# A change to a kernel

A Trainium2 kernel in Tile. Each change is traced through the code before it is run; then its result is given, and at the end why.

## The inputs

From the reference program:

~~~python
D_MODEL = 2048
BATCH = 1
SEQ = 256
DEPTH = 2
N_A_LAYERS = DEPTH // 2
N_B_LAYERS = DEPTH - N_A_LAYERS
MEM_LEN = 256
MEM_HEADS = 4
MEM_HEAD_DIM = 128
MEM_WIDTH = MEM_HEADS * MEM_HEAD_DIM
MIX_WIDTH = D_MODEL
POOL_WIDTH = MIX_WIDTH - MEM_WIDTH
POOL_WINDOWS = (2, 4, 8, 16)
N_POOL_GROUPS = len(POOL_WINDOWS)
POOL_GROUP = POOL_WIDTH // N_POOL_GROUPS
DIFF_HEAD_DIM = 64
DIFF_V_DIM = 2 * DIFF_HEAD_DIM
DIFF_HEADS = POOL_WIDTH // DIFF_V_DIM
DIFF_QK_WIDTH = DIFF_HEADS * DIFF_HEAD_DIM
DIFF_V_WIDTH = DIFF_HEADS * DIFF_V_DIM
KV_WIDTH = 2 * DIFF_QK_WIDTH + DIFF_V_WIDTH
ROPE_THETA = 500000.0
ROPE_DIM = DIFF_HEAD_DIM // 4
D_FF = 4 * D_MODEL
Q_BLOCK = 128
EPS = 1e-6
NEG_INF = -1e30
kernel_name = 'yoco_pool_diffattn_memory_hybrid'
_drawn_inputs = setup_inputs
def setup_inputs(seed: int = 0) -> dict:
    key = jax.random.key(seed)
    ks = jax.random.split(key, 20)
    f32 = jnp.float32
    def nrm(k, shape, scale):
        return jax.random.normal(k, shape, f32) * scale
    def gain(k, shape, noise=0.02):
        return 1.0 + noise * jax.random.normal(k, shape, f32)
    return {
        'x': nrm(ks[0], (BATCH, SEQ, D_MODEL), 1.0),
        'mem': nrm(ks[1], (BATCH, MEM_LEN, D_MODEL), 1.0),
        'mix_norm': gain(ks[2], (DEPTH, D_MODEL)),
        'w_in': nrm(ks[3], (DEPTH, D_MODEL, MIX_WIDTH), D_MODEL ** -0.5),
        'w_out': nrm(ks[4], (DEPTH, MIX_WIDTH, D_MODEL), 0.5 * MIX_WIDTH ** -0.5),
        'mem_norm': gain(ks[5], (DEPTH, D_MODEL)),
        'w_mem_kv': nrm(ks[6], (DEPTH, D_MODEL, 2 * MEM_WIDTH), D_MODEL ** -0.5),
        'mem_q_norm': gain(ks[7], (DEPTH, MEM_HEAD_DIM)),
        'mem_k_norm': gain(ks[8], (DEPTH, MEM_HEAD_DIM)),
        'ffn_norm': gain(ks[9], (DEPTH, D_MODEL)),
        'w_ff1': nrm(ks[10], (DEPTH, D_MODEL, D_FF), D_MODEL ** -0.5),
        'w_ff2': nrm(ks[11], (DEPTH, D_FF, D_MODEL), 0.5 * D_FF ** -0.5),
        'pool_w': nrm(ks[12], (N_A_LAYERS, N_POOL_GROUPS, POOL_GROUP, POOL_GROUP), POOL_GROUP ** -0.5),
        'pool_scale': gain(ks[13], (N_A_LAYERS, POOL_WIDTH), 0.1),
        'kv_norm': gain(ks[14], (D_MODEL,)),
        'w_kv': nrm(ks[15], (D_MODEL, KV_WIDTH), D_MODEL ** -0.5),
        'k_norm': gain(ks[16], (DIFF_HEAD_DIM,)),
        'q_norm': gain(ks[17], (N_B_LAYERS, DIFF_HEAD_DIM)),
        'diff_lambda': nrm(ks[18], (N_B_LAYERS, 4, DIFF_HEAD_DIM), 0.1),
        'subln_norm': gain(ks[19], (N_B_LAYERS, DIFF_V_DIM)),
    }
def setup_inputs(seed=0):
    import zlib
    import numpy as np
    out = dict(_drawn_inputs(seed))
    spreads = {}
    factors = {'mix_norm': 6.318,
     'mem_norm': 8.0,
     'mem_q_norm': 8.0,
     'mem_k_norm': 8.0,
     'ffn_norm': 3.539,
     'kv_norm': 8.0,
     'k_norm': 8.0,
     'q_norm': 8.0,
     'subln_norm': 8.0}
    for name, (base, spread) in spreads.items():
        noise = np.random.default_rng([zlib.crc32(name.encode()), seed]).standard_normal(out[name].shape)
        drawn = base * np.exp(spread * noise) if base else spread * noise
        out[name] = __import__('jax').numpy.asarray(drawn.astype(out[name].dtype))
    for name, factor in factors.items():
        out[name] = (out[name] * factor).astype(out[name].dtype)
    return out
~~~

## The kernel

This version passes the check below. Parts that the changes do not touch are left out, as marked.

~~~python
import math
from contextlib import ExitStack
import numpy as np
import concourse.bass as bass
import concourse.tile as tile
from concourse import mybir
from concourse._compat import with_exitstack
F32 = mybir.dt.float32
F32R = mybir.dt.float32r
BF16 = mybir.dt.bfloat16
AF = mybir.ActivationFunctionType
ALU = mybir.AluOpType
AX = mybir.AxisListType
PSUM = bass.MemoryType.PSUM
P = 128
T = 256
NK = 16
HEADS = 12
EPS = 1e-6
LAM_INIT = 0.8 - 0.6 * math.exp(-0.3)
NH = 725
NBLK = 5800
SLOTS, AHEAD, LOADS, KOFF, RAWS = 6, 3, 3, 2, 4
LAG = 4
DOWN = 36
CN = 0.5 ** (1.0 / 3.0)
LNC = math.log(CN)
G_MIX, G_MEM, G_FFN, G_KV = 0, 32, 64, 96
G_PS, G_MQ, G_MK, G_QN, G_KN, G_SUB = 112, 124, 126, 128, 129, 130
G_QR, G_KR = 131, 163
NPAR = 195
C_ID, C_MASK, C_COS, C_SIN, C_INV = 0, 128, 256, 288, 320
NCST = 336
NLAM = 256
WIN = (2, 4, 8, 16)
class Nothing:
    def _same(self, *a, **k):
        return self
    __call__ = __getattr__ = __getitem__ = __enter__ = _same
    __add__ = __radd__ = __sub__ = __rsub__ = __mul__ = __rmul__ = __floordiv__ = __neg__ = _same
    def __exit__(self, *a):
        return False
class Plan:
    def __init__(self):
        self.entries = []
        self.npos = 0
        self.jobs = []
        self.slabs = []
        self.whole = set()
    def close(self):
# ... lines 51 to 63 left out
        for p in prep:
# ... lines 65 to 70 left out
            self.need[p] = len(self.loads) - 1
        rows = sorted(self.loads, key=lambda r: r[0] == "N" and 8 * r[1] + 8 > self.npos)
        self.row = {r: h for h, r in enumerate(rows)}
        of = {}
# ... lines 75 to 79 left out
        for r in rows:
            self.order += of[r[1]] if r[0] == "N" else self.slabs[r[1]][r[2]]
class Feed:
    def __init__(self, tc, wst, wpool, rows, plan, dry):
        self.tc, self.nc, self.wst, self.wpool, self.rows = tc, tc.nc, wst, wpool, rows
# ... lines 85 to 88 left out
        self.raw = {}
        self.split = {}
        self.rows_whole = False
        self.extra = None
        if not dry:
            self.hi = wpool.tile([P, SLOTS * 512], F32R, name="hi_ring")
            self.lo = wpool.tile([P, SLOTS * 512], F32R, name="lo_ring")
            self.busy = [False] * (SLOTS + 2)
            self.at = 0
    def load(self, upto):
        while self.lp < min(upto, len(self.plan.loads)):
# ... lines 100 to 102 left out
            if r[0] == "N":
                n = min(1024, (self.plan.npos - 8 * r[1]) * P)
                t = self.wpool.tile([P, 1024], F32, tag="raw", bufs=RAWS, name=f"raw{h}")
            else:
                t = self.rows.tile([P, 1024], F32, tag="rows", bufs=3, name=f"slab{h}")
            step = 512 if self.lp == 0 else 1024
            for c in range(0, n, step):
                m = min(step, n - c)
# ... lines 111 to 113 left out
    def _slots(self, n):
        total = SLOTS + 2 if self.extra else SLOTS
        a = self.at
        if a < SLOTS < a + n:
# ... lines 118 to 120 left out
        if any(self.busy[a : a + n]):
            return None
        for i in range(a, a + n):
            self.busy[i] = True
        self.at = a + n
        return a
    def _split(self, job, src, n):
        a = self._slots(n)
        if a is None:
            return False
        if a < SLOTS:
            hi, lo = self.hi[:, a * 512 : (a + n) * 512], self.lo[:, a * 512 : (a + n) * 512]
        else:
            c = (a - SLOTS) * 512
            hi, lo = (self.extra[:, b + c : b + c + n * 512] for b in (0, 1024))
        cast = self.nc.scalar.copy(hi, src)
        if self.pp < 2:
            self.tc.keep_in_program_order(cast)
# ... lines 139 to 172 left out
    def fill(self, job):
        i = self.plan.where[job]
        while self.pp < min(i + 1 + AHEAD, len(self.plan.prep)):
            if not self._prepare(self.plan.prep[self.pp]):
                assert self.pp > i
                break
            self.pp += 1
    def free(self, job):
        for i in self.split.pop(job)[2]:
            self.busy[i] = False
    def skip(self, what):
        if self.dry:
            self.plan.entries.append(what)
        self.pos += what[4]
# ... lines 187 to 204 left out
    def block(self, what):
        hi, lo = self.quad(what)
        s = slice(self.pos % 4 * P, self.pos % 4 * P + P)
        return hi[:, s], lo[:, s]
    def used(self, n=1):
        self.pos += n
        if self.dry:
            self.plan.npos = self.pos
        elif (self.pos - 1) // 8 in self.plan.whole:
            if self.pos % 8 == 0:
                self.free(("R", self.pos // 8 - 1))
        elif self.pos % 4 == 0:
            self.free(("N", self.pos // 4 - 1))
    def slab(self, rows):
        if self.dry:
            self.plan.slabs.append(rows)
        self.slab_no += 1
        return self.slab_no - 1
    def job(self, n, j):
        job = ("S", n, j)
        if self.dry:
            self.plan.jobs.append(job)
            return Nothing(), Nothing()
        self.fill(job)
        return self.split[job][:2]
    def job_used(self, n, j):
        if not self.dry:
            self.free(("S", n, j))
# ... lines 233 to 252 left out
def trunk(ctx: ExitStack, tc: tile.TileContext, *args):
    plan = Plan()
    none = Nothing()
    program(none, none, plan, True, *[none] * len(args))
    plan.close()
    program(ctx, tc, plan, False, *args)
    return plan.order
def program(ctx, tc, plan, dry, xT, memT, par, lam, cst, wst, yT):
    nc = tc.nc
    cp = ctx.enter_context(tc.tile_pool(name="cp", bufs=1))
    sp = ctx.enter_context(tc.tile_pool(name="sp", bufs=1))
    wp = ctx.enter_context(tc.tile_pool(name="wp", bufs=1))
    tp = ctx.enter_context(tc.tile_pool(name="tp", bufs=1))
    vp = ctx.enter_context(tc.tile_pool(name="vp", bufs=1))
    pp = ctx.enter_context(tc.tile_pool(name="pp", bufs=1, space=PSUM))
# ... lines 268 to 272 left out
    def at(d, fn, rank=0):
        pend.setdefault(now[0] + d, []).append((rank, fn))
    def tick():
        now[0] += 1
        for _, fn in sorted(pend.pop(now[0], []), key=lambda r: r[0]):
            fn()
    def flush():
        while pend:
            tick()
    def vt(name):
        return vp.tile([P, T], F32, tag="v", bufs=6, name=name)
    def bk(tag, name, shape=(P, 512)):
        return pp.tile(list(shape), F32, tag=tag, bufs=1, name=name)
    turnm = [0]
    def mmt(name):
        turnm[0] += 1
        return bk(f"m{(turnm[0] - 1) % 3}", name)
    def stt(out, a, s, b, op0, op1, **kw):
        nc.vector.scalar_tensor_tensor(out=out, in0=a, scalar=s, in1=b, op0=op0, op1=op1, **kw)
    param = cp.tile([P, NPAR], F32, name="param")
    const = cp.tile([P, NCST - P], F32, name="const")
    memraw = sp.tile([P, NK, T], F32, tag="S1", name="memraw")
    resid = sp.tile([P, NK, T], F32, name="resid")
    gmem = cp.tile([P, NK], F32, name="gmem")
    nc.scalar.dma_start(gmem, par[:, G_MEM : G_MEM + NK])
    def load_mem(k, n):
        nc.sync.dma_start(memraw[:, k : k + n, :], memT[:, k : k + n, :])
    def load_x(k, n):
        nc.sync.dma_start(resid[:, k : k + n, :], xT[:, k : k + n, :])
# ... lines 302 to 314 left out
    load_mem(5, 2)
    ident = const[:, C_ID : C_ID + P]
    ones_d = cp.tile([P, P], F32, name="ones_d")
    ones_h = cp.tile([P, 2], F32, name="ones_h")
    eps = cp.tile([P, 1], F32, name="eps")
    lnc = cp.tile([P, 1], F32, name="lnc")
    nc.vector.memset(ones_d, 1.0 / 2048)
    ones_r = cp.tile([P, P], F32R, name="ones_r")
# ... lines 323 to 326 left out
    warm = pp.tile([P, P], F32, tag="st", bufs=1, name="warm")
    for _ in range(9):
        nc.tensor.matmul(warm, ones_d, ones_d, start=True, stop=True)
    def gcol(c):
        return param[:, c : c + 1]
    def rsqrt(out, mean):
        l = vt("rs_l")
        nc.scalar.activation(l, mean, AF.Ln, bias=eps)
        h = vt("rs_h")
        nc.scalar.activation(h, l, AF.Exp, bias=lnc, scale=-0.5)
        t = vt("rs_t")
        nc.scalar.activation(t, h, AF.Square)
        t2 = vt("rs_t2")
        stt(t2, mean, EPS, t, ALU.add, ALU.mult)
        stt(out, t2, 3.0 * CN * CN, h, ALU.subtract, ALU.mult, reverse0=True)
    def rough(lns, n):
        w = [cp.tile([P, 16], F32, tag="w8", bufs=8, name="rc")[:, :n] for _ in range(2)]
        for c, v, kw in lns:
            nc.scalar.activation(w[0][:, c], v, AF.Ln, **kw)
        nc.scalar.activation(w[1], w[0], AF.Exp, bias=lnc, scale=-0.5)
        return w[1]
    def rsqrt_cols(out, v, h=None):
        n = v.shape[-1]
        if h is None:
            h = rough([(slice(0, n), v, {})], n)
        w = [cp.tile([P, 16], F32, tag="w8", bufs=8, name="rc")[:, :n] for _ in range(2)]
        nc.vector.tensor_mul(w[0], h, h)
        nc.vector.tensor_mul(w[1], w[0], v)
        stt(out, w[1], 3.0 * CN * CN, h, ALU.subtract, ALU.mult, reverse0=True)
    def stat(name):
        return pp.tile([P, T], F32, tag="st", bufs=1, name=name)
    def split_gain(dst, src, g):
        nc.scalar.activation(dst[:, 0:T], src, AF.Copy, scale=g)
        stt(dst[:, T : 2 * T], src, g, dst[:, 0:T].bitcast(F32), ALU.mult, ALU.subtract)
    def split_plain(dst, src):
        nc.scalar.copy(dst[:, 0:T], src)
        nc.vector.tensor_sub(dst[:, T : 2 * T], src, dst[:, 0:T].bitcast(F32))
    def a_part(ps, w, l, n, ks, xs, first=True, last=True):
        ks = list(ks)
        i = 0
        while i < len(ks):
            two = []
            for k in ks[i : i + (1 if feed.pos % 2 else 2)]:
                two.append((i, k, *feed.block((w, l, k, n, 1))))
                feed.used()
# ... lines 372 to 381 left out
    def c_tile(ps, w, l, n, ks, xs):
        for i, k in enumerate(ks):
            hi, lo = feed.block((w, l, k, n, 1))
            nc.tensor.matmul(ps[:, 0:T], hi, xs[:, k, 0:T], start=i == 0, stop=False)
            nc.tensor.matmul(ps[:, 0:T], hi, xs[:, k, T : 2 * T], start=False, stop=False)
            nc.tensor.matmul(ps[:, 0:T], lo, xs[:, k, 0:T], start=False, stop=i == len(ks) - 1)
            feed.used()
            if feed.pos % 4 == 0:
                tick()
    def wide_step(ps, what, xs, k, i=None, w_first=False):
        i = k if i is None else i
        hi, lo = feed.quad(what)
        xh, xl = ([xs[:, k, o + t * P : o + t * P + P] for t in range(2)] for o in (0, T))
        steps = [(t, j) for t in range(2) for j in range(3)]
        if w_first:
            steps.sort(key=lambda s: s[1] == 2)
        for t, j in steps:
            a, b = ((xh[t], hi), (xl[t], hi), (xh[t], lo))[j]
# ... lines 400 to 404 left out
    def b_tile(ps, w, l, c, xs, ks=range(NK)):
        for i, k in enumerate(ks):
            wide_step(ps, (w, l, k, c, 4), xs, k, i)
    def rstd_from(name):
        st = stat("st_" + name)
        parts = tp.tile([P, 2, T], F32R, tag="rowsq", bufs=1, name="parts")
        split_plain(parts.rearrange("p a t -> p (a t)"), acc[name])
        for i in range(2):
            nc.tensor.matmul(st, ones_r, parts[:, i, :], start=i == 0, stop=i == 1)
        r = vp.tile([P, T], F32, tag="r_" + name, name="r_" + name)
        rsqrt(r, st)
        return r
    def columns(name):
        st = stat("tc_" + name)
        for i in range(2):
            nc.tensor.matmul(
                st[:, 2 * i : 2 * i + 2], acc[name][:, i * P : i * P + P], ones_d[:, 0:2],
                start=True, stop=True,
            )
        v = cp.tile([P, 2], F32, tag="m2", bufs=12, name="cv")
        nc.vector.tensor_scalar_add(v, st[:, 0:4].rearrange("p (a b) -> p a b", b=2)[:, :, 0], EPS)
        col = cp.tile([P, 2], F32, tag="c_" + name, name="c_" + name)
        rsqrt_cols(col, v)
        col2 = cp.tile([P, 2], F32, tag="d_" + name, name="d_" + name)
        nc.vector.tensor_mul(col2, col, col)
        return col, col2
    def key_rows(ps, cols, d):
        n = 512 // d
        raw = tp.tile([P, 2, 512], F32, tag="rows", bufs=3, name="krow")
        v = vp.tile([P, 2, n], F32, tag="w16", bufs=6, name="kv")
        for t in range(2):
            nc.scalar.activation(raw[:, t, :], ps[t], AF.Copy, scale=cols[0][:, t : t + 1])
            sq = tp.tile([P, 512], F32, tag="rowsq", bufs=1, name="ksq")
# ... lines 438 to 443 left out
        y = vp.tile([P, 2 * n], F32, tag="w16", bufs=6, name="ky")
# ... lines 445 to 448 left out
            nc.vector.tensor_mul(rows, rows, yb)
        return raw
    def query_rows(ps, cols, d):
        raw = tp.tile([P, 2, 512], F32, tag="rows", bufs=3, name="qrow")
        n = 512 // d
        v = vp.tile([P, 2 * n], F32, tag="w16", bufs=6, name="qv")
        for t in range(2):
            nc.scalar.copy(raw[:, t, :], ps[t])
            sq = tp.tile([P, 512], F32, tag="rowsq", bufs=1, name="qsq")
            nc.scalar.activation(sq, raw[:, t, :], AF.Square, scale=d ** -0.5)
            nc.vector.tensor_reduce(
                out=v[:, n * t : n * t + n], in_=sq.rearrange("p (h d) -> p h d", d=d),
                axis=AX.X, op=ALU.add,
            )
            nc.vector.tensor_scalar(
                out=v[:, n * t : n * t + n], in0=v[:, n * t : n * t + n],
                scalar1=cols[1][:, t : t + 1], scalar2=EPS, op0=ALU.mult, op1=ALU.add,
            )
        return raw, v
    def query_scale(v, cols):
        n = v.shape[-1] // 2
        y = vp.tile([P, 2 * n], F32, tag="y16", bufs=3, name="qy")
        rsqrt_cols(y, v)
        for t in range(2):
            nc.vector.tensor_scalar_mul(
                y[:, n * t : n * t + n], y[:, n * t : n * t + n], cols[0][:, t : t + 1]
            )
        return y
    def rope(raw, tabs):
        rows = raw.rearrange("p t (h d) -> p t h d", d=64)
        c, s = (x.rearrange("p (t d) -> p t d", t=2).unsqueeze(2) for x in tabs)
        a = cp.tile([P, 2, 8, 16], F32, tag="rope_a", bufs=1, name="ra")
        b = vp.tile([P, 2, 8, 16], F32, tag="rope_b", bufs=1, name="rb")
        nc.vector.tensor_mul(a, rows[:, :, :, 0:16], c.to_broadcast([P, 2, 8, 16]))
        nc.vector.tensor_mul(
            b[:, :, :, 0:8], rows[:, :, :, 8:16], s[:, :, :, 0:8].to_broadcast([P, 2, 8, 8])
        )
        nc.vector.tensor_mul(
            b[:, :, :, 8:16], rows[:, :, :, 0:8], s[:, :, :, 8:16].to_broadcast([P, 2, 8, 8])
        )
        nc.vector.tensor_add(rows[:, :, :, 0:16], a, b)
    def rope_tables(g, name):
        tabs = []
        for i, c in enumerate((C_COS, C_SIN)):
            t = cp.tile([P, 32], F32, name=f"{name}{i}")
            gb = param[:, g + 16 * i : g + 16 * i + 16].unsqueeze(1).to_broadcast([P, 2, 16])
            nc.vector.tensor_mul(
                t.rearrange("p (a b) -> p a b", a=2),
                const[:, c - P : c - P + 32].rearrange("p (a b) -> p a b", a=2), gb,
            )
            tabs.append(t)
        return tabs
    def turned(raw, i, tag):
        t4 = bk(tag, "tr", (P, 2, T))
        for c in range(2):
            for t in range(2):
                nc.tensor.transpose(
                    t4[:, c, t * P : t * P + P], raw[:, t, (i + c) * P : (i + c) * P + P], ident
                )
        return t4
    def turn_rows(raw, i, dst, g, tag=None):
        nc.scalar.activation(dst, turned(raw, i, tag or ("o" if i else "t")), AF.Copy, scale=g)
    held = {}
    def mem_query(src, gq, cols):
        q = vt("mq")
        sq = vt("mq_sq")
        nc.scalar.activation(sq, src, AF.Square)
        nc.scalar.activation(q, src, AF.Copy, scale=gq)
        y = cp.tile([P, 2], F32, tag="m2", bufs=12, name="mq_y")
        def stats():
            st = held["t"][:, 384:388]
            for t in range(2):
                nc.tensor.matmul(
                    st[:, 2 * t : 2 * t + 2], sq[:, t * P : t * P + P], ones_h,
                    start=True, stop=True,
                )
            v2 = cp.tile([P, 2], F32, tag="m2", bufs=12, name="mq_v")
            nc.vector.tensor_mul(v2, st.rearrange("p (a b) -> p a b", b=2)[:, :, 0], cols[1])
            nc.vector.tensor_scalar_add(v2, v2, EPS)
            def scale():
                rsqrt_cols(y, v2)
                nc.vector.tensor_mul(y, y, cols[0])
            at(1, scale)
        at(2, stats, 2)
        return q, y
    def mem_head(q, y, k, v, e, pT, out, lag, tag):
        def scores():
            s = bk(tag, "ms", (P, 2, T))
            for t in range(2):
                nc.tensor.matmul(s[:, t, :], q[:, t * P : t * P + P], k, start=True, stop=True)
            m = cp.tile([P, 2], F32, tag="m2", bufs=12, name="mm_max")
            nc.vector.tensor_reduce(out=m, in_=s, axis=AX.X, op=ALU.max, negate=True)
            nc.vector.tensor_mul(m, m, y)
            z = cp.tile([P, 2], F32, tag="m2", bufs=12, name="mm_sum")
            for t in range(2):
                nc.scalar.activation(
                    e[:, t, :], s[:, t, :], AF.Exp, bias=m[:, t : t + 1], scale=y[:, t : t + 1],
                    accum_out=z[:, t : t + 1],
                )
            def norm():
                zr = cp.tile([P, 2], F32, tag="m2", bufs=12, name="mm_rec")
                nc.vector.reciprocal(zr, z)
                for t in range(2):
                    nc.vector.tensor_scalar_mul(e[:, t, :], e[:, t, :], zr[:, t : t + 1])
            at(2, norm)
        def turn():
            t4 = bk("t", "mt", (P, 2, T))
            for mb in range(2):
                for t in range(2):
                    nc.tensor.transpose(
                        t4[:, mb, t * P : t * P + P], e[:, t, mb * P : mb * P + P], ident
                    )
            nc.scalar.copy(pT, t4)
        def pv():
            o = bk("o", "mo", (P, T))
            for mb in range(2):
                nc.tensor.matmul(o, v(mb), pT[:, mb, :], start=mb == 0, stop=mb == 1)
            nc.scalar.copy(out[:, 0:T], o)
            nc.vector.tensor_sub(out[:, T : 2 * T], o, out[:, 0:T].bitcast(F32))
        at(lag, scores, 3)
        at(lag + 4, turn, 2)
        at(lag + 8, pv, 1)
    def mem_gain(l):
        g = cp.tile([P, 1], F32, tag=f"mqg{l}", name=f"mqg{l}")
        nc.vector.tensor_scalar_mul(g, gcol(G_MQ + l), 128.0 ** -0.5)
        return g
    def add_square(key, src, first, act=False):
        if first:
            acc[key] = vp.tile([P, T], F32, tag="acc", bufs=1, name="acc")
            nc.gpsimd.tensor_mul(acc[key], src, src)
            return
        sq = vt("psq")
        if act:
            nc.scalar.activation(sq, src, AF.Square)
        else:
            nc.gpsimd.tensor_mul(sq, src, src)
        nc.gpsimd.tensor_add(acc[key], acc[key], sq)
    def later_square(n):
        if n == 0:
            acc["x"] = vp.tile([P, T], F32, tag="acc", bufs=1, name="acc")
            nc.scalar.activation(acc["x"], resid[:, 0, :], AF.Square)
            return
        sq = vt("later")
        nc.scalar.activation(sq, resid[:, n, :], AF.Square)
        nc.vector.tensor_add(acc["x"], acc["x"], sq)
    def resid_add(ps, n):
        nc.vector.tensor_add(resid[:, n, :], resid[:, n, :], ps[:, 0:T])
        nc.vector.tensor_add(resid[:, n, :], resid[:, n, :], ps[:, T : 2 * T])
    def resid_done(n, splits, square=True):
        for dst, g in splits:
            split_gain(dst[:, n, :], resid[:, n, :], gcol(g + n))
        if square:
            add_square("x", resid[:, n, :], n == 0)
    def ffn(l, xs, tags, done):
        ZS, SS = 22, 5
        za = sp.tile([P, NK, 512], F32R, tag=tags[0], name=f"za{l}")
        zb = sp.tile([P, NK, 512], F32R, tag=tags[1], name=f"zb{l}")
        room = sp.tile([P, 4096], F32, tag="big", name=f"room{l}")
        feed.extra = None if dry else sp.tile([P, 2048], F32R, tag="half", name=f"slot{l}")
# ... lines 608 to 616 left out
        def zs(j, n=1):
            s = j % ZS
            t, s = (za, s) if s < NK else (zb, s - NK)
            return t[:, s : s + n, :]
        def z(j):
            return zs(j)[:, 0, :]
        def sit(i):
            s = ZS - NK + 2 * (i % SS)
            return zb[:, s : s + 2, :].rearrange("p a c -> p (a c)")
        def both(i):
            return pairs[i % 3].rearrange("p (a c) -> p a c", a=2)
        def convert(i, late):
# ... lines 629 to 631 left out
            a11, a21, s3, s4, a12, a22, _, s2 = (part[:, c, :] for c in range(8))
            sums = pairs[i % 3].rearrange("p (a c) -> p a c", a=2)[:, :, T : 2 * T]
            def add():
                nc.vector.tensor_add(u, u, v)
            def relu():
                stt(u, u, 0.0, r[0].unsqueeze(1).to_broadcast([P, 2, T]), ALU.max, ALU.mult)
            def square():
                nc.scalar.activation(u, u, AF.Square)
            def high():
                assert dry or (2 * i < ZS or downs[0] >= 8 * ((2 * i + 1 - ZS) // NK + 1)), i
                nc.scalar.copy(zs(2 * i, 2)[:, :, 0:T], u)
            def low():
                whole[0] = 2 * i + 2
                zz = zs(2 * i, 2)
                nc.vector.tensor_sub(zz[:, :, T : 2 * T], u, zz[:, :, 0:T].bitcast(F32))
            def combine():
                nc.vector.tensor_sub(s3, a21, a11)
                nc.vector.tensor_add(
                    part[:, 6:8, :], a22.unsqueeze(1).to_broadcast([P, 2, P]), part[:, 1:3, :]
                )
                nc.vector.tensor_sub(s4, a12, s2)
            def sums_high():
                assert dry or ran[0] > i - SS, i
                nc.scalar.copy(sit(i)[:, 0:512].rearrange("p (a c) -> p a c", a=2), sums)
            def sums_low():
                h, l = (sit(i)[:, c : c + 512].rearrange("p (a c) -> p a c", a=2) for c in (0, 512))
                nc.vector.tensor_sub(l, sums, h.bitcast(F32))
                made[0] = i
            steps = (add, relu, square, high, low, combine, sums_high, sums_low)
# ... lines 661 to 677 left out
        def up_tile(j, ps):
            narrow(ps, "w_ff1", j, list(range(NK)), lambda k: xs[:, k, :])
            if not r:
                r.append(rstd_from("x"))
            nc.scalar.copy(pairs[j // 2 % 3][:, 512 * (j % 2) : 512 * (j % 2) + 512], ps)
            if j % 2:
                convert(j // 2, (1, 1, 2, 2, 3, 4, 5, 6) if j == 63 else (1, 2, 3, 4, 6, 7, 8, 10))
        def down_tile(q, n, ps):
            ks = list(range(q * NK, q * NK + NK))
# ... lines 687 to 701 left out
            downs[0] += 1
            nc.scalar.copy(dout, ps)
            def add():
                nc.vector.tensor_add(resid[:, n, :], resid[:, n, :], dout[:, 0:T])
                nc.vector.tensor_add(resid[:, n, :], resid[:, n, :], dout[:, T : 2 * T])
                if q == 3:
                    done(n)
            at(1, add)
        def bank():
            return pp.tile([P, 512], F32, tag="st", bufs=1, name="x_bank")
        def slab_jobs(i):
# ... lines 713 to 715 left out
            def plain(c, t):
                zk = z(2 * i + c)
                return zk[:, t * P : t * P + P], zk[:, T + t * P : T + t * P + P]
            def summed(c):
                return sit(i)[:, c * P : c * P + P], sit(i)[:, 512 + c * P : 512 + c * P + P]
            sides = (
                ((0, lambda: plain(0, 0)), (1, lambda: plain(1, 0))),
                ((2, lambda: summed(2)),),
                ((3, lambda: summed(3)), (4, lambda: summed(1))),
                ((5, lambda: summed(0)), (6, lambda: plain(1, 1))),
            )
            def run(j):
                assert dry or made[0] >= i, i
                hi, lo = feed.job(n, j)
                for c, (p, a) in enumerate(sides[j]):
                    s = slice(512 * c, 512 * c + 512)
                    (ah, al), ps = a(), banks[p]
                    nc.tensor.matmul(ps, al, hi[:, s], start=i == 0, stop=False)
                    nc.tensor.matmul(ps, ah, hi[:, s], start=False, stop=False)
                    nc.tensor.matmul(ps, ah, lo[:, s], start=False, stop=i == 31)
                feed.job_used(n, j)
                if j == 3:
                    ran[0] = i + 1
            return run
        def open_banks():
            ms = [f"m{(turnm[0] + i) % 3}" for i in range(3)]
            for p, tag in enumerate((*ms, "n0", "n1", "o", "t")):
                banks.append(bk(tag, f"p{p}"))
        def finish_banks():
            p1, p2, p5, p6, p3, p7, p4 = banks
            low = tp.tile([P, 2, 512], F32, tag="rows", bufs=3, name="c_a")
            upp = tp.tile([P, 2, 512], F32, tag="rows", bufs=3, name="c_b")
            c11, c12 = upp[:, 0, :], upp[:, 1, :]
            u, v = low[:, 0, :], low[:, 1, :]
            add, sub = nc.vector.tensor_add, nc.vector.tensor_sub
            nc.scalar.copy(u, p1)
            nc.scalar.copy(v, p5)
            add(c11, u, p2)
            add(u, u, p6)
# ... lines 755 to 759 left out
            def turn(h):
                c = 8 + 2 * h
                t4 = pp.tile([P, 2, T], F32, tag="t", bufs=1, name="ct")
                for e in range(2):
                    n = (2 * h + e) // 4
                    w = (2 * h + e) % 4 * P
                    for t, side in enumerate((upp, low)):
                        nc.tensor.transpose(t4[:, e, t * P : t * P + P], side[:, n, w : w + P], ident)
                nc.vector.tensor_add(resid[:, c : c + 2, :], resid[:, c : c + 2, :], t4)
                done(c)
                done(c + 1)
            for h in range(4):
                at(8 + h, lambda h=h: turn(h))
        tiles = [("f", j) for j in range(NK)]
        for q in range(3):
            n = 0
            for j in range(NK):
                tiles.append(("f", NK * q + NK + j))
                for _ in range((0, 2, 2, 1, 1, 1, 1)[j] if j < 7 else 0):
                    tiles.append(("d", q, n))
                    n += 1
# ... lines 781 to 784 left out
        def go(part):
            for t in part:
                for i, j in gaps.get(t, ()):
# ... lines 788 to 794 left out
                    if (i, j) == (31, 3):
                        finish_banks()
                        banks.append(None)
                if t >= len(tiles) - 3:
                    feed.extra = None
                ps = mmt("ff") if len(banks) != 7 else bank()
                if tiles[t][0] == "f":
                    up_tile(tiles[t][1], ps)
                else:
                    down_tile(*tiles[t][1:], ps)
        go(range(ups))
        def last():
            go(range(ups, len(tiles)))
            feed.rows_whole = False
        return last
    big = sp.tile([P, 4096], F32, tag="big", name="big0")
    half = sp.tile([P, 2048], F32, tag="half", name="half0")
# ... lines 812 to 823 left out
    mems = sp.tile([P, NK, 512], F32R, tag="S0", name="mems0")
    xs = sp.tile([P, NK, 512], F32R, tag="S2", name="xs0")
    def mem_chunk(k):
        split_gain(mems[:, k, :], memraw[:, k, :], gmem[:, k : k + 1])
    def x_chunk(k):
        split_gain(xs[:, k, :], resid[:, k, :], gcol(G_MIX + k))
    def two_squares(key, src, k):
        two = src[:, k : k + 2, :].rearrange("p a t -> p (a t)")
        if k == 0:
            acc[key] = tp.tile([P, 2 * T], F32, tag="acc2", bufs=1, name="acc2")
            nc.scalar.activation(acc[key], two, AF.Square)
            return
        sq = tp.tile([P, 512], F32, tag="rowsq", bufs=1, name="sq2")
        nc.scalar.activation(sq, two, AF.Square)
        nc.vector.tensor_add(acc[key], acc[key], sq)
        if k == NK - 2:
            both, acc[key] = acc[key], vp.tile([P, T], F32, tag="acc", bufs=1, name="acc")
            nc.vector.tensor_add(acc[key], both[:, 0:T], both[:, T : 2 * T])
    mem_chunk(0)
    kps = [mmt("mk0") for _ in range(2)]
    vps = [bk(f"n{i}", "mv0") for i in range(2)]
    mem_c = []
    for k in range(NK):
# ... lines 847 to 866 left out
    for i in range(2):
        at(8, lambda i=i: turn_rows(mrow, 2 * i, mk[:, 2 * i : 2 * i + 2, :], gcol(G_MK)))
    mv = tp.tile([P, 2, 512], F32, tag="rows", bufs=3, name="mv0")
    for t in range(2):
        nc.scalar.activation(mv[:, t, :], vps[t], AF.Copy, scale=mem_c[0][:, t : t + 1])
    cat = sp.tile([P, NK, 512], F32R, tag="S0", name="cat0")
# ... lines 873 to 875 left out
    ld = cp.tile([P, 2], F32, tag="m2", bufs=12, name="ld")
# ... lines 877 to 880 left out
    le = cp.tile([P, 2], F32, tag="m2", bufs=12, name="le")
    nc.scalar.activation(le, ld, AF.Exp)
    nlam = cp.tile([P, 1], F32, name="nlam")
# ... lines 884 to 886 left out
    x_r, x_c = [], []
    ps = [mmt("mq0"), bk("o", "mq0")]
    for k in range(NK):
        if 1 <= k < 7:
# ... lines 891 to 899 left out
    mq0 = tp.tile([P, 4, T], F32, tag="rows", bufs=3, name="mq0")
    for i in range(2):
        at(4, lambda i=i: turn_rows(rows0, 2 * i, mq0[:, 2 * i : 2 * i + 2, :], mqg0))
    for h in range(4):
        mem_head(
            mq0[:, h, :], y0.rearrange("p (t h) -> p t h", t=2)[:, :, h], mk[:, h, :],
            lambda mb, h=h: mv[:, mb, h * P : h * P + P], ebuf[h % 2], pTb, cat[:, 12 + h, :],
            6 + 4 * h, f"n{h % 2}",
        )
    pooled = sp.tile([P, 12, 512], F32R, tag="S1", name="pooled")
    def group_u(g):
        up = ups[g % 2]
        for c in range(3):
            ps = mmt("u")
            a_part(ps, "w_in", 0, 3 * g + c, range(NK), xs)
            low = vt("u_c")
            nc.scalar.copy(low, ps[:, T : 2 * T])
            nc.vector.tensor_add(low, ps[:, 0:T], low)
            nc.vector.tensor_mul(up[:, c, 16:], low, x_r[0])
# ... lines 919 to 927 left out
        for i, (o, a, b) in enumerate(steps):
            at(i + 1, lambda o=o, a=a, b=b: nc.vector.tensor_add(o, a, b))
        res = sbs[(g + 1) % 2][:, :, 16:]
        def mean():
            stt(res, cur[:, :, 16:], 1.0 / w, up[:, :, 16:], ALU.mult, ALU.subtract)
            inv = const[:, C_INV - P : C_INV - P + w].unsqueeze(1).to_broadcast([P, 3, w])
            nc.vector.tensor_mul(res[:, :, 0:w], cur[:, :, 16 : 16 + w], inv)
            nc.vector.tensor_sub(res[:, :, 0:w], res[:, :, 0:w], up[:, :, 16 : 16 + w])
        at(g + 2, mean)
        for c in range(3):
            at(g + 3 + c, lambda c=c: split_plain(pooled[:, 3 * g + c, :], res[:, c, :]))
    def group_w(g):
        for n in range(3):
            ps = bk(("n0", "n1", "o")[n], "pw")
            for i in range(3):
                hi, lo = feed.block(("pool_w", g, i, n, 1))
# ... lines 944 to 951 left out
    def out_tiles(l, cat, lead, ks, fx, between):
# ... lines 953 to 957 left out
        for n in range(NK):
            if n < 3:
                ps = first[n]
                a_part(ps, "w_out", l, n, ks, cat, first=False)
            else:
                ps = mmt("wo")
                a_part(ps, "w_out", l, n, sum(lead, []) + ks, cat)
# ... lines 965 to 973 left out
    def last_group():
        group_w(0)
        flush()
    fx = sp.tile([P, NK, 512], F32R, tag="S2", name="fx0")
    lead0 = [9, 10, 11, 6, 7, 8, 3, 4, 5, 12, 13, 14, 15]
    out_tiles(0, cat, [lead0], [0, 1, 2], fx, last_group)
    feed.skip(("w_ff1", 0, 0, 0, 4))
    down = ffn(0, fx, ("S1", "S0"), lambda n: None)
    mraw = {}
    def mem_again(p):
        mraw[p] = wp.tile([P, 4, T], F32, tag="raw", bufs=RAWS, name="memraw1")
        nc.sync.dma_start(mraw[p], memT[:, 4 * p : 4 * p + 4, :])
    def mem_ring(k):
        if k == 0:
            mraw["ring"] = sp.tile([P, 4, 512], F32R, tag="half", name="mring")
        split_gain(mraw["ring"][:, k % 4, :], mraw[k // 4][:, k % 4, :], gcol(G_MEM + 16 + k))
    at(DOWN - 14, lambda: mem_again(0))
    for k in range(3):
        at(DOWN - 3 + k, lambda k=k: mem_ring(k))
    at(DOWN - 2, lambda: mem_again(1))
    down()
    x_kv = sp.tile([P, NK, 512], F32R, tag="S2", name="x_kv")
    for n in range(NK):
        at(2 + n, lambda n=n: resid_done(n, [(x_kv, G_KV)], False))
        at(18 + n // 2, lambda n=n: later_square(n))
    x_mx = sp.tile([P, NK, 512], F32R, tag="S0", name="x_mx")
    for n in range(NK):
        at(30 + 2 * n, lambda n=n: split_gain(x_mx[:, n, :], resid[:, n, :], gcol(G_MIX + 16 + n)))
    c1 = []
    at(28, lambda: c1.extend(columns("x")))
    kv = sp.tile([P, 4096], F32, tag="big", name="big1")
    vv = kv[:, 0:3072].rearrange("p (a d) -> p a d", a=2)
    mk1 = kv[:, 3072:4096].rearrange("p (h t) -> p h t", h=4)
    mqg1 = mem_gain(1)
    kps = [mmt("mk1") for _ in range(2)]
    vps = [bk(f"n{i}", "mv1") for i in range(2)]
    for k in range(NK):
        if k + 3 < NK:
# ... lines 1012 to 1017 left out
    for i in range(2):
        at(
            8 + 2 * i,
            lambda i=i: turn_rows(mrow1, 2 * i, mk1[:, 2 * i : 2 * i + 2, :], gcol(G_MK + 1), "t"),
        )
    mv1 = tp.tile([P, 2, 512], F32, tag="rows", bufs=3, name="mv1")
    for t in range(2):
        nc.scalar.activation(mv1[:, t, :], vps[t], AF.Copy, scale=mem_c[0][:, t : t + 1])
    cat1 = sp.tile([P, NK, 512], F32R, tag="S1", name="cat1")
    halves = (slice(0, 64), slice(64, 128))
    def turn_keys(rows, i, chunk):
        t4 = turned(rows, i, "o" if i else "t")
        m, h = chunk // 6, 2 * (chunk % 6)
        for g, r in enumerate(halves):
            high, low = (
                cat1[x, h + g : h + g + 3 : 2, m * T : m * T + T] for x in (r, halves[1 - g])
            )
            nc.scalar.activation(high, t4[r], AF.Copy, scale=gcol(G_KN)[r])
            stt(low, t4[r], gcol(G_KN)[r], high.bitcast(F32), ALU.mult, ALU.subtract)
    ktab = rope_tables(G_KR, "krope")
    qtab = rope_tables(G_QR, "qrope")
    qcol = cp.tile([P, 1], F32, name="qcol")
    nc.vector.tensor_scalar_mul(qcol, gcol(G_QN), 0.125)
    def pair_of_banks(c, name):
        if c % 2:
            return [bk(f"n{i}", name) for i in range(2)]
        return [mmt(name) for _ in range(2)]
    for c in range(3):
        ps = pair_of_banks(c, "k1") if c else [mmt("k1"), bk("o", "k1")]
        b_tile(ps, "w_kv", 0, c, x_kv)
        rows = key_rows(ps, c1, 64)
        rope(rows, ktab)
        for i in range(2):
            at(
                10,
                lambda i=i, c=c, rows=rows: turn_keys(rows, 2 * i, 4 * c + 2 * i),
            )
    for c in range(3):
# ... lines 1056 to 1061 left out
    att = sp.tile([P, 8192], F32, tag="S2", name="att")
    off = [0]
    def carve(n):
        off[0] += n
        return att[:, off[0] - n : off[0]]
# ... lines 1067 to 1072 left out
    qodd = sp.tile([P, 4, 512], F32R, tag="half", name="qodd")
# ... lines 1074 to 1081 left out
    def turn_queries(rows, i, block, spot):
        t4 = bk(spot, "tq", (P, 2, T))
        for c in range(2):
            for t in range(2):
                nc.tensor.transpose(
                    t4[:, c, t * P : t * P + P], rows[:, t, (i + c) * P : (i + c) * P + P], ident
                )
        t4 = t4.rearrange("p m t -> p (m t)")
        if i == 0:
            for g, r in enumerate(halves):
                high, low, other = block[r, g, :], block[r, 2 + g, :], block[halves[1 - g], g, :]
                nc.scalar.activation(high, t4[r], AF.Copy, scale=qcol[r])
                stt(low, t4[r], qcol[r], high.bitcast(F32), ALU.mult, ALU.subtract)
                if g:
                    nc.sync.dma_start(other.bitcast(F32), high.bitcast(F32))
                else:
                    nc.scalar.activation(other, t4[r], AF.Copy, scale=qcol[r])
            return
        both = wp.tile([P, 2, 512], F32R, tag="raw", bufs=RAWS, name="both")
        nc.scalar.activation(both[:, 0, :], t4, AF.Copy, scale=qcol)
        stt(both[:, 1, :], t4, qcol, both[:, 0, :].bitcast(F32), ALU.mult, ALU.subtract)
        for g, r in enumerate(halves):
            nc.sync.dma_start(block[r, g : g + 3 : 2, :].bitcast(F32), both[r].bitcast(F32))
            nc.sync.dma_start(
                block[halves[1 - g], g, :].bitcast(F32), both[r, 0, :].bitcast(F32)
            )
    gsub = cp.tile([P, 1], F32, name="gsub")
    nc.vector.tensor_scalar_mul(gsub, gcol(G_SUB), 1.0 - LAM_INIT)
    idb = cp.tile([P, P], BF16, name="idb")
    nc.vector.tensor_copy(idb, ident)
    mkb = cp.tile([P, P], BF16, name="mkb")
    mask = vt("mask")[:, 0:P]
    nc.sync.dma_start(mask, cst[:, C_MASK : C_MASK + P])
    nc.vector.tensor_copy(mkb, mask)
    def diff_head(h, q, y, lag):
        j = h // 2
        e1, e0, a, aT = e1b[h % 2], e0b[h % 2], ab[h % 2], aTb[h % 2]
        yh = y.rearrange("p (t j m h) -> p t j m h", t=2, j=2, m=2)[:, :, j % 2, :, h % 2]
        ez = vp.tile([P, 2], F32, tag="m4", bufs=6, name="ez")
        def scores():
            s1 = bk("n0", "s1", (P, 2, T))
            s0 = bk("n1", "s0", (P, 2, P))
            for s, n in ((s1, T), (s0, P)):
                for m in range(2):
                    for i in range(2):
                        nc.tensor.matmul(
                            s[:, m, :], q[i][:, m, n - P : n], cat1[:, h, m * T : m * T + n],
                            start=i == 0, stop=False,
                        )
                    nc.tensor.matmul(s[:, m, n - P : n], idb, mkb, start=False, stop=True)
            mx = vp.tile([P, 4], F32, tag="m4", bufs=6, name="mx")
            z = vp.tile([P, 4], F32, tag="m4", bufs=6, name="z")
            for t, s in ((1, s1), (0, s0)):
                mi = mx[:, 2 * t : 2 * t + 2]
                nc.vector.tensor_reduce(out=mi, in_=s, axis=AX.X, op=ALU.max, negate=True)
                nc.vector.tensor_mul(mi, mi, yh[:, t, :])
            for t, s, e in ((1, s1, e1), (0, s0, e0)):
                for m in range(2):
                    c = 2 * t + m
                    nc.scalar.activation(
                        e[:, m, :], s[:, m, :], AF.Exp, bias=mx[:, c : c + 1],
                        scale=yh[:, t, m : m + 1], accum_out=z[:, c : c + 1],
                    )
            def norm():
                z0, z1 = (z.rearrange("p (t m) -> p t m", m=2)[:, :, m] for m in range(2))
                zr = cp.tile([P, 2], F32, tag="m2", bufs=12, name="zr")
                nc.vector.reciprocal(zr, z1)
                zl = cp.tile([P, 2], F32, tag="m2", bufs=12, name="zl")
                stt(zl, z0, nlam, zr, ALU.mult, ALU.mult)
                for t, e, dst in ((1, e1, a[:, P : P + T]), (0, e0, a[:, 0:P])):
                    stt(dst, e[:, 1, :], zl[:, t : t + 1], e[:, 0, :], ALU.mult, ALU.add)
                stt(ez, z0, EPS, z0, ALU.mult, ALU.mult)
            at(2, norm)
        def turn():
            held["t"] = bk("t", "dt")
            t3 = held["t"][:, 0:384]
            for i in range(3):
                nc.tensor.transpose(t3[:, i * P : i * P + P], a[:, i * P : i * P + P], ident)
            nc.scalar.copy(aT, t3)
        osb = []
        def pv():
            o = bk("o", "do", (P, 2, P))
            hs = slice(h * P, h * P + P)
            nc.tensor.matmul(o[:, 0, :], aT[:, 0:P], vv[:, 0, hs], start=True, stop=True)
            nc.tensor.matmul(o[:, 1, :], aT[:, P:T], vv[:, 0, hs], start=True, stop=False)
            nc.tensor.matmul(o[:, 1, :], aT[:, T : T + P], vv[:, 1, hs], start=False, stop=True)
            ss = cp.tile([P, 2], F32, tag="m2", bufs=12, name="o_ss")
            junk = vt("o_sq")
            for t in range(2):
                nc.scalar.activation(
                    junk[:, t * P : t * P + P], o[:, t, :], AF.Square, accum_out=ss[:, t : t + 1]
                )
            h2 = rough(
                [(slice(t, t + 1), ss[:, t : t + 1], dict(scale=1.0 / P, bias=ez[:, t : t + 1])) for t in range(2)],
                2,
            )
            def norm():
                v = cp.tile([P, 2], F32, tag="m2", bufs=12, name="o_v")
                stt(v, ss, 1.0 / P, ez, ALU.mult, ALU.add)
                yo = cp.tile([P, 2], F32, tag="m2", bufs=12, name="o_y")
                rsqrt_cols(yo, v, h2)
                x = vt("osb").rearrange("p (a b) -> p a b", a=2)
                for t in range(2):
                    nc.vector.tensor_scalar_mul(x[:, t, :], o[:, t, :], yo[:, t : t + 1])
                osb.append(x)
            at(3, norm)
        def back():
            f = bk("st", "o_t", (P, T))
            for t in range(2):
                nc.tensor.transpose(f[:, t * P : t * P + P], osb[0][:, t, :], ident)
            split_gain(cat1[:, h, :], f, gsub)
        at(lag, scores, 0)
        at(lag + 4, turn, 1)
        at(lag + 8, pv, 3)
        at(lag + (13 if h < 11 else 12), back, 4)
    for c in range(3):
        ps = pair_of_banks(0, "q1")
        b_tile(ps, "w_in_q", 1, c, x_mx)
        rows, v = query_rows(ps, c1, 64)
        rope(rows, qtab)
        y = query_scale(v, c1)
        for i in range(2):
            j = 2 * c + i
            q = qb[j % 2]
            spot = "st" if i else f"m{(turnm[0] + 2) % 3}"
            at(
                4,
                lambda i=i, j=j, rows=rows, spot=spot: turn_queries(rows, 2 * i, qblocks[j % 2], spot),
                i,
            )
            for g in range(2):
                diff_head(2 * j + g, q[g], y, 6 + 4 * (2 * i + g))
    ma, mb, mc = (f"m{(turnm[0] + i) % 3}" for i in range(3))
    for h in range(4):
        ps = bk((ma, mb, mc, mb)[h], "mq1")
        c_tile(ps, "w_in", 1, 12 + h, range(NK), x_mx)
        q, y = mem_query(ps[:, 0:T], mqg1, c1)
        mem_head(
            q, y, mk1[:, h, :], lambda c, h=h: mv1[:, c, h * P : h * P + P],
            em1, pT1, cat1[:, 12 + h, :], 4, ma,
        )
    fx1 = sp.tile([P, NK, 512], F32R, tag="S0", name="fx1")
    spots = (mc, mb, "n0", "n1", ma)
    low = list(range(8))
    parts = [(0, low), (1, low), (0, [12, 8]), (1, [12, 8]), (2, low + [12, 8]), (3, low + [12, 8])]
    parts += [(n, [13, 9, 14]) for n in range(4)] + [(4, low + [12, 8, 13, 9, 14])]
    parts += [(n, [10, 15, 11]) for n in range(5)]
    opened = {}
    left = {n: NK for n in range(5)}
    for n, part in parts + [(n, range(NK)) for n in range(5, NK)]:
        first = n not in opened
        if first:
            opened[n] = bk(spots[n % 5], "wo")
        left[n] = left.get(n, NK) - len(part)
        a_part(opened[n], "w_out", 1, n, part, cat1, first=first, last=left[n] == 0)
        if left[n] == 0:
            resid_add(opened[n], n)
            if n < 5:
                at(2 + n, lambda n=n: resid_done(n, [(fx1, G_FFN + 16)]))
            else:
                resid_done(n, [(fx1, G_FFN + 16)])
    flush()
    down = ffn(1, fx1, ("S2", "S1"), lambda n: nc.sync.dma_start(yT[:, n, :], resid[:, n, :]))
    down()
    flush()
    assert feed.pos + 16 * feed.slab_no == NBLK, feed.pos
def _constants():
    c = np.zeros((P, NCST), np.float32)
    c[:, C_ID : C_ID + P] = np.eye(P)
    c[:, C_MASK : C_MASK + P] = np.where(np.arange(P)[None, :] > np.arange(P)[:, None], -1e30, 0.0)
    pos = np.arange(T, dtype=np.float32)
    inv = np.float32(500000.0) ** (-(np.arange(8, dtype=np.float32) * np.float32(2.0)) / np.float32(16.0))
    ang = (pos[:, None] * inv[None, :].astype(np.float32)).astype(np.float32)
    cos, sin = np.cos(ang), np.sin(ang)
    for t in range(2):
        r = slice(t * P, t * P + P)
        c[:, C_COS + 16 * t : C_COS + 16 * t + 16] = np.concatenate([cos[r], cos[r]], 1)
        c[:, C_SIN + 16 * t : C_SIN + 16 * t + 16] = np.concatenate([-sin[r], sin[r]], 1)
    c[:, C_INV : C_INV + 16] = (1.0 / np.arange(1, 17)).astype(np.float32)
    return c
def _params(a):
    p = np.zeros((P, NPAR), np.float32)
    for l in range(2):
        p[:, G_MIX + 16 * l : G_MIX + 16 * l + 16] = a["mix_norm"][l].reshape(16, P).T
        p[:, G_MEM + 16 * l : G_MEM + 16 * l + 16] = a["mem_norm"][l].reshape(16, P).T
# ... lines 1267 to 1271 left out
    for c, rows, g in ((G_QN, G_QR, a["q_norm"][0]), (G_KN, G_KR, a["k_norm"])):
        for b in (0, 64):
            p[b : b + 16, c] = 1.0
            p[b + 16 : b + 64, c] = g[16:]
        p[:, rows : rows + 32] = np.concatenate([g[0:16], g[8:16], g[0:8]])[None]
    p[:, G_SUB] = a["subln_norm"][0]
    return p
def kernel(**inputs):
# ... lines 1280 to 1282 left out
    def chunks(v):
        return np.ascontiguousarray(v.reshape(T, NK, P).transpose(2, 1, 0))
# ... lines 1285 to 1292 left out
    args = [
        nc.dram_tensor(n, v.shape, mybir.dt.from_np(v.dtype), kind="ExternalInput").ap()
        for n, v in arrays.items()
    ]
    args.append(nc.dram_tensor("in_w", (NH, P, 1024), F32, kind="ExternalInput").ap())
    args.append(nc.dram_tensor("out_y", (P, NK, T), F32, kind="ExternalOutput").ap())
# ... lines 1299 to 1302 left out
    mats["pool_w"] = a["pool_w"][0]
    mats["w_kv"] = a["w_kv"][None]
    q = a["w_in"][:, :, :1536].reshape(2, 2048, 2, 3, 2, P)
    mats["w_in_q"] = q.transpose(0, 1, 3, 4, 2, 5).reshape(2, 2048, 1536)
# ... lines 1307 to 1318 left out
~~~

## The check

Each version is built for the chip and then run in the instruction-level simulator with its race detector on. The run must end, and the outputs must be finite and agree with the reference within bounds. A version can fail by a data race, a semaphore race, a deadlock, NaN or inf, wrong values, a read of memory that it has not written, or a refusal by the build. The simulator fills memory that was never written with NaN and refuses most reads of bytes that still belong to an earlier tile. Tile gives a tile its slot at its first write; tiles of one tag take their slots in the order in which the code first writes them, while other ready work may be reordered; a deadlock over slots is found when the kernel is built.

## Change 1, to the kernel above

~~~diff
--- before.py
+++ after.py
@@ -516,12 +516,15 @@
         nc.scalar.activation(q, src, AF.Copy, scale=gq)
         y = cp.tile([P, 2], F32, tag="m2", bufs=12, name="mq_y")
         def stats():
-            st = held["t"][:, 384:388]
+            held["sums"] = sums
+        def sums(st):
             for t in range(2):
                 nc.tensor.matmul(
                     st[:, 2 * t : 2 * t + 2], sq[:, t * P : t * P + P], ones_h,
                     start=True, stop=True,
                 )
+            return lambda: root(st)
+        def root(st):
             v2 = cp.tile([P, 2], F32, tag="m2", bufs=12, name="mq_v")
             nc.vector.tensor_mul(v2, st.rearrange("p (a b) -> p a b", b=2)[:, :, 0], cols[1])
             nc.vector.tensor_scalar_add(v2, v2, EPS)
@@ -529,7 +532,7 @@
                 rsqrt_cols(y, v2)
                 nc.vector.tensor_mul(y, y, cols[0])
             at(1, scale)
-        at(2, stats, 2)
+        at(2, stats, -1)
         return q, y
     def mem_head(q, y, k, v, e, pT, out, lag, tag):
         def scores():
@@ -1153,11 +1156,14 @@
                 stt(ez, z0, EPS, z0, ALU.mult, ALU.mult)
             at(2, norm)
         def turn():
-            held["t"] = bk("t", "dt")
-            t3 = held["t"][:, 0:384]
+            dt = bk("t", "dt")
+            sums = held.pop("sums", None)
+            root = sums(dt[:, 384:388]) if sums else None
             for i in range(3):
-                nc.tensor.transpose(t3[:, i * P : i * P + P], a[:, i * P : i * P + P], ident)
-            nc.scalar.copy(aT, t3)
+                nc.tensor.transpose(dt[:, i * P : i * P + P], a[:, i * P : i * P + P], ident)
+            nc.scalar.copy(aT, dt[:, 0:384])
+            if root:
+                root()
         osb = []
         def pv():
             o = bk("o", "do", (P, 2, P))
@@ -1184,7 +1190,7 @@
                 for t in range(2):
                     nc.vector.tensor_scalar_mul(x[:, t, :], o[:, t, :], yo[:, t : t + 1])
                 osb.append(x)
-            at(3, norm)
+            at(2, norm)
         def back():
             f = bk("st", "o_t", (P, T))
             for t in range(2):
@@ -1192,8 +1198,8 @@
             split_gain(cat1[:, h, :], f, gsub)
         at(lag, scores, 0)
         at(lag + 4, turn, 1)
-        at(lag + 8, pv, 3)
-        at(lag + (13 if h < 11 else 12), back, 4)
+        at(lag + 8, pv, -2)
+        at(lag + 12, back, -1)
     for c in range(3):
         ps = pair_of_banks(0, "q1")
         b_tile(ps, "w_in_q", 1, c, x_mx)
~~~

### Trace

1. The hunks, in order.
   - `mem_query.stats` now only stores a callback, `held["sums"] = sums`. The two 2-column matmuls move into `sums(st)`, and the `v2` arithmetic and `at(1, scale)` move into `root(st)`. Touched: PSUM tag "t", SBUF tag "m2".
   - `stats` changes rank from 2 to -1, still at delay 2.
   - `diff_head.turn` names its bank `dt`, pops the callback, issues the sums matmuls at columns 384:388, then three transposes, the copy to `aT`, then `root()`.
   - In `pv`, `norm` goes from delay 3 to 2 (reads tag "o", writes an `osb` tile of tag "v").
   - `pv` goes from rank 3 to -2; `back` goes to delay 12, rank -1 (tag "st", `cat1`).

2. Tick times. Let E be the tick at the end of the last `b_tile` (c=2). The body of `wide_step` that would show its tick is left out; the lags `6 + 4 * (2 * i + g)` space four heads over 16 ticks, consistent with one tick per k, though this is not visible. For heads 8 to 11, lags 6, 10, 14, 18 give `scores` at E+6, 10, 14, 18, `turn` at E+10, 14, 18, 22, `pv` at E+14, 18, 22, 26. With 16 ticks per tile, head 7 has `scores` at E+2, `turn` at E+6, `pv` at E+10. `c_tile` ticks at `feed.pos % 4 == 0`, so 16 blocks give four ticks, and `mem_query` is called at E+4, E+8, E+12, E+16.

3. Does each stored callback meet a turn? `at(2, stats, -1)` fires at E+6, E+10, E+14, E+18. Turns of heads 7, 8, 9, 10 fire on exactly those ticks at rank 1. `tick` runs `sorted(..., key=lambda r: r[0])`, so -1 precedes 1: the callback is stored, then popped. The last (h=3) is stored and popped at E+18, with another turn still due at E+22. Callbacks are four ticks apart, so none is overwritten. Earlier turns see `held.pop("sums", None)` return None and skip `root`.

4. Is `y` ready for the memory scores? `root` runs in the same tick (E+6), `at(1, scale)` gives E+7, and `mem_head(..., 4, ma)` runs `scores` at E+8. For h=3: E+18, E+19, E+20. `nc.vector.tensor_mul(m, m, y)` therefore follows the write of `y` in trace order, the same gaps as the old rank-2 call.

5. Names and dry run. `sums` and `root` are closures of `mem_query`, bound before any tick calls them; the locals of the same name in `turn` are assigned before use. In the dry pass `dt` is `Nothing`, subscriptable, and the callback is a real function, so both passes follow the same control flow. No printed line still reads `held["t"]`; left-out regions near the `carve` lines cannot be checked.

6. Does putting the sums before the transposes spoil a value in the bank? `dt` is 512 fp32 columns, one 2 KiB bank. The sums write 384:386 and 386:388 with `start=True, stop=True`; the transposes write 0:384 in fp32. The Trainium skill (PSUM page) says that `first_mm` clears written bits over the bank and not data, so the sums' data survive the transposes. No later matmul accumulates onto them. Columns of the two groups are disjoint.

7. Can ScalarE's copy and VectorE's `v2` multiply collide in that bank? `nc.scalar.copy(aT, dt[:, 0:384])` and the read of `dt[:, 384:388]` are accesses of one tile. Two engines in one bank and quadrant would raise an error, yet Tile serialises same-bank accesses of two engines within a tensor, and `st` is a slice of `dt`. The TensorE writes before them are ordered by the same tracking. `v2` reads one PSUM tensor plus `cols[1]` in SBUF, so it stays within VectorE's limit of one PSUM input.

8. Could the earlier matmuls wait on something behind them? They need `sq`, a ScalarE square issued at E+4, and the slot of "t". The preceding "t" user is either an earlier diff turn or a memory `turn` at E+12, 16, 20, 24; its reader is the copy in that same callback. No dependence points forward on TensorE, so no cycle appears.

9. `norm` one tick earlier. It reads `o`, `ss`, `ez` and `h2`, all produced by `pv` two ticks before or earlier. Bank "o" in the memory phase: diff `pv` at E+14+4k, `norm` at E+16+4k rank 0, memory `pv` at E+16+4h rank 1, next diff `pv` at E+18. At E+16 `norm` is traced before the memory matmuls take the bank; at E+18 the memory copy and subtract are already traced. The old norm at E+17 came after that takeover, so the order becomes cleaner.

10. Ring depths. "w8" has eight: `rough` at E+14 takes two, `scale` at E+15 takes four, `norm` at E+16 takes two, eight in all while `h2` is live; fits. "m4" has six: `ez` now lives from L+2 to L+10. At L+8 there are two live `ez`, plus `mx` and `z`: four. At L+10, `pv` having rank -2 registers its `norm` ahead of the new scores' norm, so the old `ez` is read before the third is written. "m2" has twelve, and `ss` lives one tick less. "v" has six: `q`, `sq`, `junk`, `osb` overlap for at most about four.

11. `pv` at rank -2. It reads `aTb[h % 2]` written by `turn` at L+4. The turn in its own tick, L+8, is head h+1's and writes the other buffer. The next turn on the same buffer is at L+12, after `pv` at L+8. `vv` is untouched. Safe.

12. `back` at L+12. `osb.append(x)` happens at L+10, so `osb[0]` exists for every head, h=11 included (norm E+28, back E+30). "st": backs of the previous group fall at E+2, 6, 10, 14, while `turn_queries` uses "st" at E+4, and its reads are in its callback; no overlap.

13. Do consumers and producers of `cat1` stay in order? `back` overwrites `cat1[:, h, :]`, which held the keys read by that head's `scores` at L, twelve ticks earlier. Output tiles must be traced after the write: heads 8, 9, 10 now write at E+18, 22, 26 instead of 19, 23, 27, and head 11 stays at E+30. Every write is earlier or unchanged, so no reader in the `parts` list moves in front of one. Memory columns 12 to 15 keep E+16+4h. The tick lines in `a_part` are left out, but the relation only improves.

14. Weighing. No fault follows from the printed lines. The riskiest new access is the sums matmul into `dt[:, 384:388]` ahead of the transposes, read later by `root`; it is closed by the shared tile and by bits, not data, being cleared, while the rank order -1 before 1 closes the handoff. The remaining doubt is the unseen tick in `wide_step`. The forecast is that the changed version passes.

Verdict before the run: it passes the check (chance of passing: 88 in 100).

### Result

The version passed the check.

## Why change 1 passed

A near version deadlocked:

~~~text
DeadlockException: Deadlock detected!
Tile slab485_12624 (needed by I-12625, InstDMACopy from kernel.py::111) is waiting for a slot of tag 'rows' of pool 'tp' (bufs=3); all of that tag's slots are held by mv1_8666, slab477_12463, slab478_12483.
Tile mt_11184 (needed by I-11185, InstMatmult from kernel.py::558) is waiting for a slot of tag 't' of pool 'pp' (bufs=1); all of that tag's slots are held by dt_11121.
Tile ms_11360 (needed by I-11361, InstMatmult from kernel.py::538) is waiting for a slot of tag 'm2' of pool 'pp' (bufs=1); all of that tag's slots are held by ms_11190.
[cut]
~~~

From that version to this one:

~~~diff
--- before.py
+++ after.py
@@ -517,5 +517,6 @@
         y = cp.tile([P, 2], F32, tag="m2", bufs=12, name="mq_y")
         def stats():
-            st = held["t"][:, 384:388]
+            held["sums"] = sums
+        def sums(st):
             for t in range(2):
                 nc.tensor.matmul(
@@ -523,4 +524,6 @@
                     start=True, stop=True,
                 )
+            return lambda: root(st)
+        def root(st):
             v2 = cp.tile([P, 2], F32, tag="m2", bufs=12, name="mq_v")
             nc.vector.tensor_mul(v2, st.rearrange("p (a b) -> p a b", b=2)[:, :, 0], cols[1])
@@ -1154,9 +1157,12 @@
             at(2, norm)
         def turn():
-            held["t"] = bk("t", "dt")
-            t3 = held["t"][:, 0:384]
+            dt = bk("t", "dt")
+            sums = held.pop("sums", None)
+            root = sums(dt[:, 384:388]) if sums else None
             for i in range(3):
-                nc.tensor.transpose(t3[:, i * P : i * P + P], a[:, i * P : i * P + P], ident)
-            nc.scalar.copy(aT, t3)
+                nc.tensor.transpose(dt[:, i * P : i * P + P], a[:, i * P : i * P + P], ident)
+            nc.scalar.copy(aT, dt[:, 0:384])
+            if root:
+                root()
         osb = []
         def pv():
~~~

`sums(dt[:, 384:388])` runs inside the `turn` that has just made the tile and is the first write that takes the single slot of "t", and `root()` ends that callback. So every access to the bank is traced before another tile of "t".

The near version already had `at(2, stats, -1)` but still read `held["t"]`. At rank -1, `stats` precedes that tick's `turn` at rank 1 and so reaches back to the previous turn's bank. With E the tick when the last query heads are registered, head 8's `turn` makes a bank at E+10, the first memory `turn` asks for "t" at E+12, and the third `stats` still writes the E+10 bank at E+14. That bank cannot be released before an access traced after its successor's first write.

The message agrees: `mt_11184` waits for 't', held by `dt_11121`; the E+10 and E+14 ticks are likely, since the late access is not named. Late tracing alone need not deadlock, since ready work may be reordered: the kernel before the change read "o" in `norm` at E+17, after the memory `pv` of E+16, and passed. Here the late accesses are the matmuls and the `tensor_mul` into `v2`, and the cycle likely closes through `v2`. Its SBUF tag "m2" must first give a tile to the second memory head's `mm_sum` of E+12, whose Exp overwrites `em1` and so waits for the `mt` transposes that read `em1`. The 'rows' and 'm2' waits are likely downstream.

The one slot comes from the code (`bufs=1`) and its holder from the message; that a tile's release waits for all its accessors is Tile's rule. Before the change, `stats` at rank 2 followed the same tick's `turn`, so it used the fresh bank.

The trace in hindsight. The forecast was right. Step 3 decided it, with -1 before 1 and the pop in the same tick; step 8 supplied the slot argument but did not say that the old `held["t"]` would now be stale. Step 8 is false in "its reader is the copy in that same callback": a diff bank carrying sums has two readers, the copy and the `tensor_mul` in `root`, both in that callback, so its conclusion stands. The other numbers recount correctly. Steps 2, 3, 4, 12 and 13 lean on left-out tick lines only for heads before 8 or for `a_part`; the ticks of heads 8 to 11 against the memory heads follow from the printed `c_tile`. The pass settles the doubts on left-out `held["t"]` readers and the `wide_step` tick for the simulator; the chip is not run.

To carry over. When a callback's rank moves across the one that allocates a single-slot tile it reads through a shared name, check which tile the name holds at that moment and whether another tile of the tag is first written before that access.
